# A change to a kernel

A Trainium2 kernel in raw Bass. Each change is traced through the code before it is run; then its result is given, and at the end why.

## The inputs

From the reference program:

~~~python
D_MODEL = 1024
BATCH = 1
SEQ = 1024
DEPTH = 2
DEC_BATCH = 1
DEC_SEQ = 64
PAST_LEN = 512
CHUNK = 64
QBLK = 128
N_A = DEPTH // 2
N_B = DEPTH - N_A
H_A = 8
DK_A = 64
DV_A = 2 * DK_A
QA = H_A * 2 * DK_A
H_B = 16
KV_B = 4
G_B = H_B // KV_B
DH_B = 64
D_FF = 2816
CONV_W = 3
PLE_DIM = 256
N_BUCKETS = 32
MAX_DIST = 128
EPS = 1e-6
NEG = -1e30
kernel_name = "yoco_diffattn_fox_stream_step"
_drawn_inputs = setup_inputs
def setup_inputs(seed: int = 0) -> dict:
    key = jax.random.key(seed)
    ks = jax.random.split(key, 32)
    def nrm(k, shape, scale):
        return jax.random.normal(k, shape, jnp.float32) * scale
    D = D_MODEL
    return {
        'x_prompt': nrm(ks[0], (BATCH, SEQ, D), 1.0),
        'x_sample': nrm(ks[1], (DEC_BATCH, DEC_SEQ, D), 1.0),
        'p_prompt': nrm(ks[2], (DEPTH, BATCH, SEQ, PLE_DIM), 1.0),
        'p_sample': nrm(ks[3], (DEPTH, DEC_BATCH, DEC_SEQ, PLE_DIM), 1.0),
        'cache_a_k': nrm(ks[4], (N_A, DEC_BATCH, H_A, PAST_LEN, 2 * DK_A), 1.0),
        'cache_a_v': nrm(ks[5], (N_A, DEC_BATCH, H_A, PAST_LEN, DV_A), 1.0),
        'cache_b_k': nrm(ks[6], (DEC_BATCH, KV_B, PAST_LEN, DH_B), 1.0),
        'cache_b_v': nrm(ks[7], (DEC_BATCH, KV_B, PAST_LEN, DH_B), 1.0),
        'cache_b_logf': jax.nn.log_sigmoid(nrm(ks[8], (DEC_BATCH, H_B, PAST_LEN), 1.0) + 2.0),
        'state_ffn_conv': nrm(ks[9], (DEPTH, DEC_BATCH, CONV_W - 1, 2 * D_FF), 1.0),
        'attn_norm': 1.0 + nrm(ks[10], (DEPTH, D), 0.01),
        'w_qkv_a': nrm(ks[11], (N_A, D, 3 * QA), D ** -0.5),
        'lambda_qk': nrm(ks[12], (N_A, 4, DK_A), 0.1),
        'subln_a': 1.0 + nrm(ks[13], (N_A, DV_A), 0.01),
        'w_o_a': nrm(ks[14], (N_A, H_A * DV_A, D), (H_A * DV_A) ** -0.5),
        'rel_bias': nrm(ks[15], (N_BUCKETS, H_A), 0.5),
        'kv_norm': 1.0 + nrm(ks[16], (D,), 0.01),
        'w_kvf_b': nrm(ks[17], (D, 2 * KV_B * DH_B + H_B), D ** -0.5),
        'b_f': 2.0 + nrm(ks[18], (H_B,), 0.1),
        'w_q_b': nrm(ks[19], (N_B, D, H_B * DH_B), D ** -0.5),
        'w_o_b': nrm(ks[20], (N_B, H_B * DH_B, D), (H_B * DH_B) ** -0.5),
        'ffn_norm': 1.0 + nrm(ks[21], (DEPTH, D), 0.01),
        'w_ffn_in': nrm(ks[22], (DEPTH, D, 2 * D_FF), D ** -0.5),
        'ffn_conv_w': nrm(ks[23], (DEPTH, CONV_W, 2 * D_FF), CONV_W ** -0.5),
        'ffn_conv_b': nrm(ks[24], (DEPTH, 2 * D_FF), 0.01),
        'w_ffn_out': nrm(ks[25], (DEPTH, D_FF, D), D_FF ** -0.5),
        'ple_norm': 1.0 + nrm(ks[26], (DEPTH, D), 0.01),
        'w_ple_gate': nrm(ks[27], (DEPTH, D, D), D ** -0.5),
        'w_ple_proj': nrm(ks[28], (DEPTH, PLE_DIM, D), PLE_DIM ** -0.5),
        'final_norm': 1.0 + nrm(ks[29], (D,), 0.01),
    }
def setup_inputs(seed=0):
    import zlib
    import numpy as np
    out = dict(_drawn_inputs(seed))
    spreads = {}
    factors = {'cache_b_logf': 28.199,
     'attn_norm': 4.536,
     'subln_a': 7.956,
     'kv_norm': 23.065,
     'ffn_norm': 5.054,
     'ffn_conv_b': 7.19,
     'ple_norm': 64.0,
     'final_norm': 34.438,
     'cache_a_k': 8.0,
     'cache_a_v': 8.0,
     'cache_b_k': 3.498,
     'cache_b_v': 5.118,
     'b_f': 3.295}
    for name, (base, spread) in spreads.items():
        noise = np.random.default_rng([zlib.crc32(name.encode()), seed]).standard_normal(out[name].shape)
        drawn = base * np.exp(spread * noise) if base else spread * noise
        out[name] = __import__('jax').numpy.asarray(drawn.astype(out[name].dtype))
    for name, factor in factors.items():
        out[name] = (out[name] * factor).astype(out[name].dtype)
    return out
~~~

## The kernel

This version passes the check below. Parts that the changes do not touch are left out, as marked.

~~~python
from contextlib import ExitStack
import numpy as np
import concourse.bass as bass
from concourse import mybir
F32 = mybir.dt.float32
F32R = mybir.dt.float32r
ALU = mybir.AluOpType
ACT = mybir.ActivationFunctionType
AX = mybir.AxisListType
P = 128
D = 1024
KT = D // P
TP, TS = 1024, 64
# ... lines 14 to 20 left out
PLE = 256
# ... lines 22 to 24 left out
SEGS = [(0, 384), (384, 384), (768, 320)]
# ... lines 26 to 31 left out
F_ADDS = 6
F_CHUNKS, F_JOBS = 4 + 4 * 5 + 2, 8 + 4 * 5 * 5 + 22
U_KEPT = 12 + 3 * PAIRS
JOB_BANKS = (7, 1, 2, 4, 6, 5, 0, 3)
LAST_BANKS = (7, 4, 6, 5, 3)
# ... lines 37 to 66 left out
ADDS = {"A": 0, "F0": 24, "B": 24 + 24 * F_ADDS, "F1": 48 + 24 * F_ADDS}
GS = {"A": group_starts("A"), "B": group_starts("B")}
NG = {k: v[-1] for k, v in GS.items()}
TILES_A = 72
# ... lines 71 to 74 left out
    kind, s = AT_STEP[t]
# ... lines 76 to 86 left out
    kind, s = TOKENS[t]
# ... lines 88 to 103 left out
TURNED_A = turn_order_a()
# ... lines 105 to 135 left out
def program(nc, x_prompt, x_sample, p_prompt, p_sample, cache_a_k, cache_a_v, cache_b_k, cache_b_v,
# ... lines 137 to 142 left out
    with ctx:
# ... lines 144 to 156 left out
        ident = place(C0, [P, P])
# ... lines 158 to 161 left out
        tail = place(C0 + 976, [P, 176])
# ... lines 163 to 203 left out
        act_hi = place(S0, [P, 2, T], F32R)
        act_lo = place(S0 + 2 * T, [P, 2, T], F32R)
# ... lines 206 to 265 left out
        tail_rows = place(S0 + 8 * T, [88, 2, P])
        ptok = place(S0 + 4 * T, [P, 9, PLE])
# ... lines 268 to 283 left out
        ps = ctx.enter_context(nc.psum_tensor("ps", [P, 8, 512], F32))
# ... lines 285 to 308 left out
        gemm_done, chunk_done = sem("gemm_done"), sem("chunk_done")
# ... lines 310 to 329 left out
        add_done = sem("add_done")
        u_kept, pad_set, conv_step, sig_done = sem("u_kept"), sem("pad_set"), sem("conv_step"), sem("sig_done")
        gated, ff_made, ff_high, ff_low = sem("gated"), sem("ff_made"), sem("ff_high"), sem("ff_low")
        tail_turned, tail_kept, conv_stored = sem("tail_turned"), sem("tail_kept"), sem("conv_stored")
        p_loaded, p_turned, p_high, p_low = sem("p_loaded"), sem("p_turned"), sem("p_high"), sem("p_low")
# ... lines 335 to 388 left out
        def _(sp):
# ... lines 390 to 411 left out
            def qkv_chunk(kind, h):
                n0 = 1024 * (1, 0, 2)[kind] + 128 * h
                raw, loaded = (qkv_raw, qkv_loaded) if h else (first_raw[kind], qkv_first[kind])
# ... lines 415 to 506 left out
            def ffn(l):
                c0, g0 = at[f"F{l}"]
# ... lines 509 to 692 left out
        def _(pool):
# ... lines 694 to 719 left out
            def weigh(c, gain):
# ... lines 721 to 723 left out
                rows = w_raw[slot].rearrange("p (k n) -> p k n", n=P)
# ... lines 725 to 743 left out
            def pair_weights(l, n):
# ... lines 745 to 779 left out
                pool.tensor_tensor(S["S4"][2], S["A12"][2], S["S2"][2], ALU.subtract).then_inc(s_made, 1)
# ... lines 781 to 801 left out
            def split_qkv(kind, h):
# ... lines 803 to 805 left out
                pool.tensor_tensor(qkv_lo[kind], raw, qkv_hi[kind].bitcast(F32), ALU.subtract).then_inc(qkv_split, 1)
            def keys_rest(h, s):
# ... lines 808 to 810 left out
                pool.tensor_tensor(k_lo[:, a:a + w], k_raw[:, 0:w], k_hi[:, a:a + w].bitcast(F32), ALU.subtract).then_inc(k_low, 1)
# ... lines 812 to 814 left out
            def split_output_a(h, s):
# ... lines 816 to 827 left out
                pool.tensor_tensor(lo, o_raw[:, a:a + w], hi.bitcast(F32), ALU.subtract).then_inc(oa_split, 1)
# ... lines 829 to 841 left out
            for n in range(TILES_A + 4):
# ... lines 843 to 847 left out
                job = job_at(n)
# ... lines 849 to 866 left out
            def split_values(i):
# ... lines 868 to 874 left out
                pool.tensor_tensor(v_both[:, :, 64:P], vb_raw, v_both[:, :, 0:64].bitcast(F32), ALU.subtract).then_inc(v_split, 1)
# ... lines 876 to 880 left out
            def split_output(U, s):
# ... lines 882 to 888 left out
                else:
                    pool.wait_ge(chunk_done, cb + 8)
# ... lines 891 to 893 left out
                pool.tensor_tensor(lo, o_rawb[:, a:a + w], hi.bitcast(F32), ALU.subtract).then_inc(o_split, 1)
# ... lines 895 to 903 left out
            for n in range(TILES_B + 1):
# ... lines 905 to 920 left out
                if t == (3 if U < 7 else 1):
                    if U >= 6:
                        pool.wait_ge(w_loaded[c % 2], 16 * (c // 2 + 1))
                        pool.wait_ge(chunk_done, c - 1)
# ... lines 925 to 940 left out
        def _(pe):
# ... lines 942 to 945 left out
            def column_jobs(c, i, per, before=None, first_h=None, segments=(0, 1, 2), first_k=0):
# ... lines 947 to 949 left out
                for s in segments:
# ... lines 951 to 959 left out
                    m.then_inc(gemm_done if s < 2 else chunk_done, 1)
            def row_jobs(c, i, per, hi, lo, freed, jobs_before, always=False, ready=None, banks=4):
                for half in range(2):
                    slot = (c + half) % 2
                    pe.wait_ge(w_split, reg(i, per, c + half + 1))
                    for n in range(4):
                        for s, (a, w) in enumerate(SEGS):
# ... lines 967 to 976 left out
                            m.then_inc(gemm_done if j % 12 < 11 else chunk_done, 1)
# ... lines 978 to 1006 left out
            for b in range(9):
                rows = P if b < 8 else TS
# ... lines 1009 to 1034 left out
            def transposes(srcs, freed, bank, by=t_free):
                if not (isinstance(freed, int) and freed == 0):
                    pe.wait_ge(by, freed)
                for b, src in enumerate(srcs):
                    rows = src.shape[0]
                    m = pe.transpose(ps[:, bank, 128 * b:128 * b + rows], src, ident[0:rows, 0:rows])
                m.then_inc(t_done, 1)
            def bank_kept(i):
                kind, index = TURNED_A[i]
                kept = {"P": t_high, "K": ktok_kept, "V": v_kept, "C": kc_low, "O": ot_kept}[kind]
                pe.wait_ge(kept, index + 1)
# ... lines 1046 to 1054 left out
            def tokens_a(kind, index):
                if kind == "C":
                    pe.wait_ge(kc_loaded, 16 * (index + 1))
# ... lines 1058 to 1061 left out
                pe.wait_ge(rawed, index + 1)
# ... lines 1063 to 1070 left out
            def scores_a(n):
# ... lines 1072 to 1087 left out
                for c0, c1, kh, kl, kc in pieces:
                    for term, (q, k) in enumerate(((q_hi, kh), (q_hi, kl), (q_lo, kh))):
                        for m in range(2):
                            rows = slice(64 * m, 64 * m + 64)
# ... lines 1092 to 1133 left out
            def attention_a():
# ... lines 1135 to 1145 left out
                for n in range(TILES_A + 3):
                    u = n - 2
                    job = job_at(n) if n < TILES_A else None
# ... lines 1149 to 1152 left out
                    if job is not None:
                        qkv_job(job, 0, 4)
# ... lines 1155 to 1160 left out
                    if job is not None:
                        qkv_job(job, 4, KT)
            def project_a():
                for j in range(8):
                    def sum_free(s, j=j):
# ... lines 1166 to 1169 left out
                        else:
                            pe.wait_ge(add_done, 3 * j + s - 2)
# ... lines 1172 to 1175 left out
            def scores_b(n, m):
# ... lines 1177 to 1197 left out
                w = 128 if t < 8 else TS
                pe.matmul(psf[:, 1024 * m + width - w:1024 * m + width], ident_r[:, :], causal_r[:, P - w:P], start=False,
                          stop=True, skip_group_check=True).then_inc(s_done, 1)
            def values_b(k):
# ... lines 1202 to 1208 left out
                for b, (_, vi, r) in enumerate(groups[g]):
# ... lines 1210 to 1224 left out
            def queries_b(U, first, end):
                c = cb + U
                for e in range(first, end):
# ... lines 1228 to 1235 left out
                    if k == KT - 1:
                        mm.then_inc(gemm_done if s < 2 else chunk_done, 1)
            attention_a()
            project_a()
            def ffn(l):
                c0 = at[f"F{l}"][0]
                u0, a0 = U_KEPT * l, ADDS[f"F{l}"]
# ... lines 1243 to 1245 left out
                def first_up(c):
                    first_h = 24 * (1 if l == 0 else 4)
                    for s, (a, n) in enumerate(SEGS):
                        for q in range(2):
# ... lines 1250 to 1256 left out
                            m.then_inc(gemm_done if s < 2 else chunk_done, 1)
# ... lines 1258 to 1300 left out
                def down(j):
                    b, tiles, wide = j % 2, 4 if j < 5 else 2, 2 if j < 5 else 4
                    for job in range(24):
                        h, r = divmod(job, 3 * wide)
# ... lines 1305 to 1309 left out
                        J = 24 * j + job
                        if j == 5:
                            bank = LAST_BANKS[job % 5]
                            pe.wait_ge(add_done, a0 + (J - 4 if job >= 5 else 112 + JOB_BANKS.index(bank) + 1))
                        else:
                            bank = JOB_BANKS[J % 8]
                            if J >= 8:
                                pe.wait_ge(add_done, a0 + J - 7)
# ... lines 1318 to 1321 left out
                            elif J == 5:
                                pe.wait_ge(u_kept, u0 + U_KEPT)
                            elif J == 7:
                                pe.wait_ge(sums_made, SUMS_MADE + 6 * PAIRS * (l + 1))
                        for k in range(tiles):
                            cc = 128 * wide * k + 128 * n
                            if job == 0:
                                pe.wait_ge(ff_low, NFF * l + 4 * j + k + 1)
# ... lines 1330 to 1335 stand in the diff
                for j in range(6):
# ... lines 1337 to 1358 stand in the diff
                for q in range(2):
                    column_jobs(c0 + 2 + q, 0, 0, (lambda s: pe.wait_ge(gate_done, 24 * l + s + 1)) if q else None,
                                None if q else 24 * nn)
                with pe.Fori(0, 2) as i:
                    for q in range(2):
                        column_jobs(c0 + 4 + q, i, 2, lambda s, q=q: pe.wait_ge(gate_done, reg(i, 6, 24 * l + 3 * q + s + 4)))
                column_jobs(c0 + 8, 0, 0, lambda s: pe.wait_ge(gate_done, 24 * l + s + 16))
                last_column_job(c0 + 9, nn + 1, lambda s: pe.wait_ge(gate_done, 24 * l + s + 19))
# ... lines 1367 to 1369 left out
            def turn_tokens(n):
# ... lines 1371 to 1373 left out
                for g in range(3):
                    transposes([kvraw[n % 2][:, a0:a0 + 128] for a0, _ in BLOCKS[4 * g:4 * g + 4]], *freed(KV_TURNS[n] + g))
# ... lines 1376 to 1432 left out
            for j in range(8):
                def sum_free(s, j=j):
# ... lines 1435 to 1437 left out
                    else:
                        pe.wait_ge(add_done, ADDS["B"] + 3 * j + s - 2)
# ... lines 1440 to 1445 left out
            for b, (a0, _) in enumerate(BLOCKS):
                if b % 3 == 0:
                    pe.wait_ge(hn_done, 24 * 6 + KT * (b // 3 + 1))
                for half in range(2):
# ... lines 1450 to 1452 left out
                    for k in range(4):
                        m = pe.transpose(ps[:, 4 + g % 4, 128 * k:128 * k + 128], yb[:, 4 * half + k, a0:a0 + 128], ident[:, :])
                    m.then_inc(y_turned, 1)
        @block.scalar
        def _(act):
            def wait_column_job(c, g, i, per_c, per_g, s):
                if s < 2:
                    act.wait_ge(gemm_done, reg(i, per_g, g + s + 1))
                else:
                    act.wait_ge(chunk_done, reg(i, per_c, c + 1))
            def square(n, k):
                st = n - 1
                if k >= 3:
                    act.wait_ge(acc_done, 6 * st + k - 2)
                act.activation(acc if k == 0 else sq[k % 2], x[:, k, :], ACT.Square).then_inc(sq_done, 1)
            def squares(n, x_sem, x_count, x_step):
                for k in range(KT - 1):
                    act.wait_ge(x_sem, x_count + x_step * (k + 1))
                    square(n, k)
            def square_last(n, s):
# ... lines 1473 to 1481 stand in the diff
                else:
                    act.wait_ge(first_summed, 3 * s + 3)
                act.activation(rstd[:, a:a + w], ps[:, s if n else 4 + s, 0:w], ACT.Ln, bias=eps_mean).then_inc(ln_done, 1)
                act.wait_ge(ln_done, 3 * n + s + 1)
                act.activation(rstd[:, a:a + w], rstd[:, a:a + w], ACT.Exp, scale=-0.5).then_inc(rstd_done, 1)
            def high_step(n, j):
                a, w = SEGS[j // KT]
                act.wait_ge(hn_done, 24 * n + j + 1)
                act.activation(h_hi[:, j % KT, a:a + w], norm_hn(n, j)[:, 0:w], ACT.Copy).then_inc(hh_done, 1)
            def weights_high(c, i):
                slot = c % 2
                act.wait_ge(w_loaded[slot], reg(i, 96, 16 * (c // 2 + 1)))
                act.wait_ge(chunk_done, reg(i, 12, c - 1))
                act.activation(w_hi[slot], w_raw[slot], ACT.Copy).then_inc(w_high_act, 1)
            def norm_high(n):
                for j in range(1, 24):
                    if j == 3 and n in (1, 4):
                        weights_high(at["F0" if n == 1 else "F1"][0] + 1, 0)
                    if j in (2, 5):
                        root(n, (0, 2, 5).index(j))
                    high_step(n, j)
            def norm_first(n, adds):
                act.wait_ge(add_done, adds - 2)
                square_last(n, 0)
                root(n, 0)
                act.wait_ge(add_done, adds - 1)
                square_last(n, 1)
                high_step(n, 0)
                act.wait_ge(add_done, adds)
                square_last(n, 2)
            def load_tokens(b):
# ... lines 1513 to 1517 left out
                else:
                    act.dma_start(xtok[8][0:TS, :], x_sample[0]).then_inc(tok_loaded[5], 16)
            act.dma_start(ident, c_ident).then_inc(ident_loaded, 16)
# ... lines 1521 to 1530 left out
            def bias_rows_kept():
                act.wait_ge(consts_loaded, 96)
                act.activation(causal_r, causal_in, ACT.Copy).then_inc(setup_a, 1)
                act.wait_ge(ident_loaded, 16)
                act.activation(ident_r, ident, ACT.Copy).then_inc(setup_a, 1)
                act.wait_ge(rel_made, 1)
                act.activation(rel_rows, ps[0:8, 7, 0:RELW], ACT.Copy).then_inc(rel_copied, 1)
            def qkv_weights_high(kind, h):
# ... lines 1539 to 1544 left out
                act.activation(qkv_hi[kind], qkv_raw if h else first_raw[kind], ACT.Copy).then_inc(qkv_high, 1)
            for g in range(18):
                b, half = divmod(g, 2)
                n = P if b < 8 else TS
# ... lines 1549 to 1559 left out
            def first_high(steps):
                for j in steps:
                    if j in (0, 2, 5):
                        root(0, (0, 2, 5).index(j))
# ... lines 1564 to 1567 left out
                    act.activation(h_hi[:, j % KT, a:a + w], first_hn(j)[:, 0:w], ACT.Copy).then_inc(hh_done, 1)
# ... lines 1569 to 1571 left out
            def probabilities_kept(n):
                for g, blocks in enumerate(groups_of("A", n % 9)):
# ... lines 1574 to 1579 left out
                    act.activation(aT[:, k % 2, 0:w], ps[:, 4 + i % 2, 0:w], ACT.Copy).then_inc(t_high, 1)
            def exponentials_a(n, m):
                t = n % 9
                w = 128 * (t + 1) if t < 8 else PAST + TS
# ... lines 1584 to 1595 left out
            def job_kept(kind, h, s):
# ... lines 1597 to 1600 left out
                if kind == "K":
                    act.activation(k_hi[:, a:a + w], src, ACT.Copy).then_inc(k_high, 1)
# ... lines 1603 to 1605 left out
                    act.activation(k_raw[:, 0:w], src, ACT.Copy).then_inc(k_rawed, 1)
                elif kind == "Q":
                    act.activation(q_hi[:, a:a + w], src, ACT.Copy, scale=0.125).then_inc(q_high, 1)
                else:
                    if i:
                        act.wait_ge(t_done, SLOT_A["V", i - 1] + 1)
                    act.activation(v_raw[:, 0:w], src, ACT.Copy).then_inc(v_rawed, 1)
            def cached_keys_high(h):
                i = SLOT_A["C", h]
                act.wait_ge(t_done, i + 1)
                act.activation(kc_hi, ps[:, 4 + i % 2, 0:PAST], ACT.Copy).then_inc(kc_high, 1)
            def queries_high(U, s, bank):
# ... lines 1618 to 1622 left out
                for m in range(2):
                    q = act.activation(q_both[0:64, m, a:a + w], ps[64 * m:64 * m + 64, bank, 0:w], ACT.Copy, scale=0.125)
                q.then_inc(q_high, 1)
            def high_b(k):
# ... lines 1627 to 1631 left out
                act.activation(bT_hi[:, k % 2, 0:w], ps[:, 4 + k % 2, 0:w], ACT.Copy).then_inc(t_high, 1)
# ... lines 1633 to 1637 left out
            def output_top(n):
# ... lines 1639 to 1642 left out
                act.activation(o_top[r:r + 64, :, :].rearrange("p m q -> p (m q)"), ps[0:64, 6, 0:256], ACT.Copy).then_inc(o_half, 1)
            act.preload_act_table_set("natural_log_exp_and_others")
# ... lines 1645 to 1662 left out
            def ffn(l):
                c0, g0 = at[f"F{l}"]
                u0, f0 = NU * l, NFF * l
                S = slots[l]
                def combined_high(k):
                    made = 12 * l + 3 * k
                    for i, t in enumerate((0, 2, 1)):
                        act.wait_ge(comb_made, COMB_MADE + made + i + 1)
                        act.activation(t_hi[t][:, k, :], t_raw[t][:, k, :], ACT.Copy).then_inc(comb_high, 1)
                def fourth_high(k):
                    act.wait_ge(comb_hn, COMB_HN + 4 * l + k + 1)
                    if k >= 2:
                        act.wait_ge(gemm_done, g0 + 8)
                    act.activation(t4_hi[k], t4_sum[l][k], ACT.Copy).then_inc(fourth_made, 1)
# ... lines 1677 to 1686 left out
                def block_high(name):
                    act.activation(S[name][0], S[name][2], ACT.Copy).then_inc(blk_high, 1)
# ... lines 1689 to 1694 left out
                def last_segment(ub, bank):
                    act.activation(ub[:, 2 + 768:2 + 1024], ps[:, bank, 0:256], ACT.Copy)
                    act.activation(ub[:, 1028:1028 + TS], ps[:, bank, 256:320], ACT.Copy).then_inc(u_kept, 1)
# ... lines 1698 to 1705 left out
                def tile_high(j, k):
# ... lines 1707 to 1712 left out
                    else:
                        act.wait_ge(chunk_done, c0 + 4 + 4 * (j - 1))
                    act.activation(h_hi[:, 4 * b + k, :], ff_raw[b][:, k, :] if j else ff_first[:, k, :], ACT.Copy).then_inc(ff_high, 1)
                def kept(q, s):
# ... lines 1717 to 1722 left out
                    if q < 2 and s < 2:
                        act.wait_ge(gemm_done, g0 + 2 * s + q + 1)
                    else:
                        wait_column_job(c0 + q, g0 + 2 * q, 0, 0, 0, s)
                    if s < 2:
                        act.activation(ub[:, 2 + a:2 + a + w], ps[:, bank, 0:w], ACT.Copy).then_inc(u_kept, 1)
                    else:
                        last_segment(ub, bank)
                def first_copied(n):
# ... lines 1732 to 1735 left out
                    act.activation(p1_sum, ps[:, 0, 0:384], ACT.Copy).then_inc(p1_kept, 1)
                def pair(n):
# ... lines 1738 to 1766 left out
                    act.activation(ubuf[0][:, 2:386], ps[:, 0, 0:384], ACT.Copy).then_inc(u_kept, 1)
# ... lines 1768 to 1783 left out
                act.preload_act_table_set("sigmoid_and_others")
# ... lines 1785 to 1810 left out
                act.wait_ge(blk_done, BLK_DONE + 8 * (PAIRS * (l + 1) - 1) + 8)
                weights_high(c0 + 5, 0)
                first_tap(u0 + NU - 1, NFF - 1, 0)
                sigmoid(NFF - 1, u0 + NU - 1)
                for c in range(c0 + 6, c0 + F_CHUNKS):
                    j, h = divmod(c - c0 - 6, 4)
                    if j < 4 or j == 4 and h < 2:
                        tile_high(j + 1, h)
# ... lines 1819 to 1842 stand in the diff
                        act.wait_ge(gemm_done, g0 + 11 * half + j % 12 + 1)
# ... lines 1844 to 1849 stand in the diff
                    w = SEGS[s][1]
                    wait_column_job(c0 + 2 + k, g0 + 22 + 2 * k, 0, 0, 0, s)
                    if k:
                        act.wait_ge(gated_pj, 24 * l + 3 * k + s - 2)
                    act.activation(gate[:, s, 0:w], ps[:, s, 0:w], ACT.Sigmoid).then_inc(gate_done, 1)
                for k in range(KT - 1):
                    for s in range(3):
                        gate_kept(k, s)
                    if k:
                        act.wait_ge(ple_added, 24 * l + 3 * k)
                        square(n + 1, k - 1)
                act.wait_ge(ple_added, 24 * l + 21)
                square(n + 1, KT - 2)
# ... lines 1863 to 1866 left out
                root(n + 1, 0)
# ... lines 1868 to 1877 left out
            squares(1, add_done, 0, 3)
# ... lines 1879 to 1897 left out
            def keys_high(p):
                act.wait_ge(kvf_kept, 3 * p + 6)
                act.wait_ge(kk_stored, 32 * p)
                act.activation(kk_hi[:, 0:TP], kvraw[p][:, 0:TP], ACT.Copy).then_inc(kk_high, 1)
                act.activation(kk_hi[:, TP + PAST:NK], kvraw[p][:, TP:T], ACT.Copy).then_inc(kk_high, 1)
            def cached_high(p):
                k = KV_TURNS[p] + 3
                act.wait_ge(t_done, len(TURNED_A) + k + 1)
                act.activation(kk_hi[:, TP:TP + PAST], ps[:, 4 + k % 2, 0:PAST], ACT.Copy).then_inc(kk_high, 1)
            ck, gk = at["K"]
            def keep_kv(n, segments):
                for s in segments:
# ... lines 1910 to 1914 left out
                    act.activation(kvraw[n % 2][:, a:a + w], ps[:, s, 0:w], ACT.Copy).then_inc(kvf_kept, 1)
# ... lines 1916 to 1931 left out
            act.activation(c_first[:, 0:TP], fb[0][:, 0:TP], ACT.Copy, scale=-1.0).then_inc(c_high, 1)
            act.activation(c_first[:, TP:NK], fb[3][:, 0:PAST + TS], ACT.Copy, scale=-1.0).then_inc(c_high, 1)
# ... lines 1934 to 1936 left out
            for m in range(2):
                act.activation(q_pick[64:P, m, :], pick[64:P, m:m + 1].broadcast_to([64, T]), ACT.Copy).then_inc(picked, 1)
# ... lines 1939 to 1966 left out
            squares(4, add_done, ADDS["B"], 3)
            norm_first(4, ADDS["B"] + 24)
# ... lines 1969 to 1971 left out
            for s in (1, 2):
                root(6, s)
            for b in range(9):
# ... lines 1975 to 1977 left out
                act.activation(ytok[b % 4][:, 512:1024], ps[:, 4 + (2 * b + 1) % 4, :], ACT.Copy).then_inc(y_kept_a, 1)
                act.wait_ge(y_kept_a, b + 1)
                act.wait_ge(y_kept_v, b + 1)
                dst, rows = (y_p[0, 128 * b:128 * b + 128, :], slice(0, P)) if b < 8 else (y_s[0], slice(64, P))
                act.dma_start(dst, ytok[b % 4][rows, :]).then_inc(y_stored[b % 4], 16)
            for s in range(4):
                act.wait_ge(y_stored[s], 48 if s == 0 else 32)
            act.wait_ge(conv_stored, 64)
        @block.vector
        def _(dve):
            def wait_column_job(c, g, i, per_c, per_g, s):
                if s < 2:
                    dve.wait_ge(gemm_done, reg(i, per_g, g + s + 1))
                else:
                    dve.wait_ge(chunk_done, reg(i, per_c, c + 1))
            def add_rows(c, g, i, per_c, per_g, between, banks):
                for j in range(24):
                    half = j // 12
                    if j % 12 < 11:
                        dve.wait_ge(gemm_done, reg(i, per_g, g + 11 * half + j % 12 + 1))
                    else:
                        dve.wait_ge(chunk_done, reg(i, per_c, c + half + 1))
                    a, w = SEGS[j % 3]
                    xs = x[:, j // 3, a:a + w]
                    dve.tensor_tensor(xs, xs, ps[:, banks[j % len(banks)], 0:w], ALU.add).then_inc(add_done, 1)
                    if between is not None:
                        between(j)
# ... lines 2005 to 2010 left out
            def squares_between(n, last):
                def between(job):
                    if job == last or (job % 3 == 1 and 7 <= job < 22):
                        add_squares(n, job // 3 - 1)
                return between
            def normalise(n, last=False, steps=range(24)):
                st, col = n, NORMS[n]
                def low(j):
                    k, (a, w) = j % KT, SEGS[j // KT]
                    dve.wait_ge(hh_done, 24 * n + j + 1)
                    dve.tensor_tensor(h_lo[:, k, a:a + w], norm_hn(n, j)[:, 0:w], h_hi[:, k, a:a + w].bitcast(F32),
                                      ALU.subtract).then_inc(hl_done, 1)
# ... lines 2023 to 2064 left out
            def first_normalised(steps):
                def low(j):
                    k, (a, w) = j % KT, SEGS[j // KT]
                    dve.wait_ge(hh_done, j + 1)
                    dve.tensor_tensor(h_lo[:, k, a:a + w], first_hn(j)[:, 0:w], h_hi[:, k, a:a + w].bitcast(F32),
                                      ALU.subtract).then_inc(hl_done, 1)
# ... lines 2071 to 2084 left out
            dve.tensor_tensor(nlam, lexp[:, 1:2], lexp[:, 0:1], ALU.subtract).then_inc(setup_v, 1)
            dve.wait_ge(setup_v, 4)
            dve.tensor_scalar(nlam, nlam, LAM_INIT, None, ALU.subtract).then_inc(setup_v, 1)
# ... lines 2088 to 2134 left out
            def tokens_kept(kind, index):
                i = SLOT_A[kind, index]
                src = ps[:, 4 + i % 2, :]
                if kind == "C":
                    dve.wait_ge(kc_high, index + 1)
                    dve.tensor_tensor(kc_lo, src, kc_hi.bitcast(F32), ALU.subtract).then_inc(kc_low, 1)
# ... lines 2141 to 2147 left out
            def queries_low_a(h, s):
# ... lines 2149 to 2151 left out
                dve.scalar_tensor_tensor(q_lo[:, a:a + w], ps[:, j if j < 3 else 7, 0:w], 0.125, q_hi[:, a:a + w].bitcast(F32),
                                         ALU.mult, ALU.subtract).then_inc(qkv_kept, 1)
            def queries_low(U, s, bank):
                a, w = SEGS[s]
                dve.wait_ge(q_high, 24 + 3 * U + s + 1)
                for m in range(2):
                    q = dve.scalar_tensor_tensor(q_both[64:P, m, a:a + w], ps[64 * m:64 * m + 64, bank, 0:w], 0.125,
                                                 q_both[0:64, m, a:a + w].bitcast(F32), ALU.mult, ALU.subtract)
                q.then_inc(qkv_kept, 1)
            def low_b(k):
# ... lines 2162 to 2164 left out
                dve.tensor_tensor(bT_lo[:, k % 2, 0:w], ps[:, 4 + k % 2, 0:w], bT_hi[:, k % 2, 0:w].bitcast(F32),
                                  ALU.subtract).then_inc(t_free, 1)
# ... lines 2167 to 2189 left out
            for n in range(TILES_A + 3):
# ... lines 2191 to 2207 left out
                job = job_at(n) if n < TILES_A else None
                if job is not None and job[0] == "Q":
                    queries_low_a(job[1], job[2])
                if n < 3:
                    first_normalised(range(16 + 3 * n, min(19 + 3 * n, 24)))
            def add_columns(c0, g0, n):
                between = squares_between(n, 21)
                for j in range(24):
                    a, w = SEGS[j % 3]
                    wait_column_job(c0 + j // 3, g0 + 2 * (j // 3), 0, 0, 0, j % 3)
                    dve.tensor_tensor(x[:, j // 3, a:a + w], x[:, j // 3, a:a + w], ps[:, j % 3, 0:w], ALU.add).then_inc(add_done, 1)
                    between(j)
# ... lines 2220 to 2223 left out
            def ffn(l):
                c0, g0 = at[f"F{l}"]
# ... lines 2226 to 2230 left out
                def combined_fourth(k):
# ... lines 2232 to 2234 left out
                    dve.tensor_tensor(t4_sum[l][k], t4_raw[k], t_raw[1][:, k, :], ALU.subtract).then_inc(comb_hn, 1)
                def combined_low(k):
                    done = 12 * l + 3 * k
                    for i, t in enumerate((0, 2, 1)):
                        dve.wait_ge(comb_high, COMB_HIGH + done + i + 1)
                        dve.tensor_tensor(t_lo[t][:, k, :], t_raw[t][:, k, :], t_hi[t][:, k, :].bitcast(F32),
                                          ALU.subtract).then_inc(comb_low, 1)
                def fourth_low(k):
                    dve.wait_ge(fourth_made, FOURTH_MADE + 4 * l + k + 1)
                    dve.tensor_tensor(t4_lo[k], t4_sum[l][k], t4_hi[k].bitcast(F32), ALU.subtract).then_inc(comb_low, 1)
                def tile_low(j, k):
                    b = j % 2
                    dve.wait_ge(ff_high, f0 + 4 * j + k + 1)
                    dve.tensor_tensor(h_lo[:, 4 * b + k, :], ff_raw[b][:, k, :] if j else ff_first[:, k, :], h_hi[:, 4 * b + k, :].bitcast(F32),
                                      ALU.subtract).then_inc(ff_low, 1)
                def padded(unit, t, kind, ready, sums=0):
# ... lines 2251 to 2257 left out
                    for part, a in ((0, TP), (1, T + 2)):
                        dve.tensor_scalar(two_columns(tail, n + 88 * part), ub[:, a:a + 2], 1.0, None,
# ... lines 2260 to 2292 left out
                def last_low(n):
# ... lines 2294 to 2297 left out
                    dve.tensor_tensor(lo, raw, hi.bitcast(F32), ALU.subtract).then_inc(sums_made, 1)
# ... lines 2299 to 2317 left out
                def add_tiles(j, jobs=range(24)):
                    for job in jobs:
                        h, r = divmod(job, 6)
                        c, g = c0 + 4 + 4 * j + h, g0 + 8 + 20 * j + 5 * h
                        if r < 5:
                            dve.wait_ge(gemm_done, g + r + 1)
                        else:
                            dve.wait_ge(chunk_done, c + 1)
                        a, w = SEGS[job % 3]
                        xs = x[:, job // 3, a:a + w]
                        dve.tensor_tensor(xs, xs, ps[:, JOB_BANKS[(24 * j + job) % 8], 0:w], ALU.add).then_inc(add_done, 1)
                        if job % 6 == 3 and (j < 4 or job < 12):
# ... lines 2330 to 2350 left out
                padded(u0 + 3, 1, 1, 12)
                last_low(0)
                tapped(u0 + 3, 1, 1)
                gate_tile(1, u0 + 3)
                for n in range(PAIRS):
                    pair(n)
                gate_half(PAIRS - 1)
# ... lines 2358 to 2374 stand in the diff
                def sums(i, first=False, last=False):
                    for q in range(2):
                        for s, (a, w) in enumerate(SEGS):
                            if last and q and s == 1:
                                add_squares(n + 1, KT - 2)
                            if last and q and s == 2:
                                normalise(n + 1, l == 1, range(2))
# ... lines 2382 to 2400 left out
            for s, (a, w) in enumerate(SEGS):
                wait_column_job(ck, gk, 0, 0, 0, s)
                dve.tensor_scalar(fb[0][:, a:a + w], ps[0:16, s, 0:w], bf_col, None, ALU.add).then_inc(kvf_kept, 1)
            def keys_low(n):
                dve.wait_ge(kk_high, 3 * n + 2)
                for d, k0, w in ((0, 0, TP), (TP, TP + PAST, TS)):
                    dve.tensor_tensor(kk_lo[:, k0:k0 + w], kvraw[n][:, d:d + w], kk_hi[:, k0:k0 + w].bitcast(F32),
                                      ALU.subtract).then_inc(kk_low, 1)
            def keep_turned(n):
# ... lines 2410 to 2415 left out
                if n < 2:
                    k = KV_TURNS[n] + 3
                    dve.wait_ge(kk_high, 3 * n + 3)
                    dve.tensor_tensor(kk_lo[:, TP:TP + PAST], ps[:, 4 + k % 2, 0:PAST], kk_hi[:, TP:TP + PAST].bitcast(F32),
                                      ALU.subtract).then_inc(t_free, 1)
# ... lines 2421 to 2427 left out
            dve.tensor_scalar(fb[1], fb[3], 1.0, None, ALU.subtract).then_inc(lf_step_v, 1)
            step(3)
            dve.scalar_tensor_tensor(fb[5], fb[1], 0.0, fb[1], ALU.is_equal, ALU.add).then_inc(lf_step_v, 1)
            dve.tensor_tensor(pick[:, 0:2], ident[:, 64:66], ident[:, 66:68], ALU.add).then_inc(pick_made, 1)
# ... lines 2432 to 2446 left out
            dve.scalar_tensor_tensor(fb[5], fb[0], 0.0, fb[5], ALU.min, ALU.subtract).then_inc(lf_step_v, 1)
            step(10)
            dve.tensor_copy(lcat[:, PAST:PAST + TS], fb[5][:, TP:T]).then_inc(lf_step_v, 1)
# ... lines 2450 to 2453 left out
            dve.tensor_tensor_scan(fb[3][:, 0:PAST + TS], one[0:16].broadcast_to([16, PAST + TS]), lcat, 0.0, ALU.mult,
# ... lines 2455 to 2460 left out
            dve.scalar_tensor_tensor(c_second[:, 0:TP], fb[0][:, 0:TP], -1.0, c_first[:, 0:TP].bitcast(F32), ALU.mult,
                                     ALU.subtract).then_inc(c_low, 1)
            dve.scalar_tensor_tensor(c_second[:, TP:NK], fb[3][:, 0:PAST + TS], -1.0, c_first[:, TP:NK].bitcast(F32),
                                     ALU.mult, ALU.subtract).then_inc(c_low, 1)
# ... lines 2465 to 2506 left out
def head_rows(dram, head, blocks):
    v = dram[bass.ds(head, 1)].rearrange("a t d -> (a t) d")
    if v.shape[0] == TS:
# ... lines 2510 to 2517 left out
_OUTS = [(1, TP, D), (1, TS, D), (1, 1, HA, TP, P), (1, 1, HA, TP, P), (1, KVB, TP, DHB), (1, KVB, TP, DHB),
         (1, HB, TP), (2, 1, 2, 2 * DFF), (1, 1, HA, TS, P), (1, 1, HA, TS, P), (1, KVB, TS, DHB),
         (1, KVB, TS, DHB), (1, HB, TS), (2, 1, 2, 2 * DFF)]
# ... lines 2521 to 2529 left out
def kernel(**inputs):
# ... lines 2531 to 2539 left out
    for n, shape in enumerate(_OUTS):
# ... lines 2541 to 2544 left out
~~~

## The check

Each version is built for the chip and then run in the instruction-level simulator with its race detector on. The run must end, and the outputs must be finite and agree with the reference within bounds. A version can fail by a data race, a semaphore race, a deadlock, NaN or inf, wrong values, a read of memory that it has not written, or a refusal by the build. The simulator fills memory that was never written with NaN and refuses most reads of bytes that still belong to an earlier tile.

## Change 1, to the kernel above

~~~diff
--- before.py
+++ after.py
@@ -1330,6 +1330,20 @@
                             m = three(ps[:, bank, 0:w], w_hi[c % 2][:, cc:cc + 128], w_lo[c % 2][:, cc:cc + 128],
                                       h_hi[:, 4 * b + k, a:a + w], h_lo[:, 4 * b + k, a:a + w], k == 0, k == tiles - 1)
                         m.then_inc(gemm_done if r < 3 * wide - 1 else chunk_done, 1)
+                        if j == 5 and job in (1, 7):
+                            turn_layer_tokens(job // 6)
+                def turn_layer_tokens(k):
+                    if k == 0:
+                        pe.wait_ge(p_loaded, 32 * (l + 1))
+                        pe.wait_ge(add_done, a0 + 112 + JOB_BANKS.index(0) + 1)
+                    else:
+                        pe.wait_ge(p_low, 6 * l + 3)
+                    for s in range(3):
+                        for b in range(3):
+                            rows = P if 3 * s + b < 8 else TS
+                            m = pe.transpose(ps[:, s, 128 * b:128 * b + rows], ptok[0:rows, 3 * s + b, 128 * k:128 * k + 128],
+                                             ident[0:rows, 0:rows])
+                        m.then_inc(p_turned, 1)
                 first_up(c0)
                 for n in range(PAIRS):
                     pair(n)
@@ -1337,22 +1351,14 @@
                     down(j)
                 pe.wait_ge(tail_set, 2 * NU * (l + 1))
                 pe.wait_ge(u_kept, U_KEPT * (l + 1))
+                pe.wait_ge(add_done, a0 + 24 * F_ADDS - 4)
                 for kind in range(2):
-                    pe.transpose(ps[0:88, kind, 0:P], tail[:, 88 * kind:88 * kind + 88], ident[:, :]).then_inc(tail_turned, 1)
+                    pe.transpose(ps[0:88, 3, 128 * kind:128 * kind + 128], tail[:, 88 * kind:88 * kind + 88],
+                                 ident[:, :]).then_inc(tail_turned, 1)
             def ple(l):
                 c0 = at[f"P{l}"][0]
                 nn = 2 if l == 0 else 5
-                pe.wait_ge(p_loaded, 32 * (l + 1))
-                pe.wait_ge(tail_kept, 2 * (l + 1))
                 pe.wait_ge(add_done, ADDS[f"F{l}"] + 24 * F_ADDS)
-                for k in range(2):
-                    for s in range(3):
-                        j = 3 * k + s
-                        for b in range(3):
-                            rows = P if 3 * s + b < 8 else TS
-                            m = pe.transpose(ps[:, j, 128 * b:128 * b + rows], ptok[0:rows, 3 * s + b, 128 * k:128 * k + 128],
-                                             ident[0:rows, 0:rows])
-                        m.then_inc(p_turned, 1)
                 pe.wait_ge(p_low, 6 * (l + 1))
                 norm(nn)
                 row_jobs(c0, 0, 0, act_hi, act_lo, pj_kept, lambda k: 24 * l + k)
@@ -1473,9 +1479,9 @@
                 a, w = SEGS[s]
                 act.wait_ge(acc_done, 6 * (n - 1) + 5)
                 act.activation(sq[1][:, a:a + w], x[:, KT - 1, a:a + w], ACT.Square).then_inc(sq_last, 1)
-            def root(n, s):
+            def root(n, s, loaded=False):
                 a, w = SEGS[s]
-                if s == 0:
+                if s == 0 and not loaded:
                     act.preload_act_table_set("natural_log_exp_and_others")
                 if n:
                     act.wait_ge(mean_done, 3 * (n - 1) + s + 1)
@@ -1819,24 +1825,27 @@
                     weights_high(c, 0)
             def ple(l, n):
                 c0, g0 = at[f"P{l}"]
-                act.wait_ge(chunk_done, c0 - 2)
                 act.wait_ge(ff_low, NFF * (l + 1))
                 act.dma_start(ptok[:, 0:8, :], p_prompt[l, 0].rearrange("(b p) d -> p b d", p=P)).then_inc(p_loaded, 16)
                 act.dma_start(ptok[0:TS, 8, :], p_sample[l, 0]).then_inc(p_loaded, 16)
-                squares(n, add_done, ADDS[f"F{l}"] + 24 * (F_ADDS - 1), 3)
+                def layer_tokens_high(k):
+                    for s, (a, w) in enumerate(SEGS):
+                        act.wait_ge(p_turned, 6 * l + 3 * k + s + 1)
+                        act.activation(act_hi[:, k, a:a + w], ps[:, s, 0:w], ACT.Copy).then_inc(p_high, 1)
+                for k in range(KT - 1):
+                    if k in (1, 3):
+                        layer_tokens_high(k // 2)
+                    act.wait_ge(add_done, ADDS[f"F{l}"] + 24 * (F_ADDS - 1) + 3 * (k + 1))
+                    square(n, k)
+                act.preload_act_table_set("natural_log_exp_and_others")
                 act.wait_ge(add_done, ADDS[f"F{l}"] + 24 * F_ADDS)
                 for s in range(3):
                     square_last(n, s)
+                for s in range(3):
+                    root(n, s, True)
                 for r, dram in enumerate((conv_p, conv_s)):
                     act.wait_ge(tail_kept, 2 * l + r + 1)
                     act.dma_start(dram[l, 0].rearrange("r (n p) -> (r n) p", p=P), tail_rows[:, r, :]).then_inc(conv_stored, 16)
-                for k in range(2):
-                    for s, (a, w) in enumerate(SEGS):
-                        act.wait_ge(p_turned, 6 * l + 3 * k + s + 1)
-                        act.activation(act_hi[:, k, a:a + w], ps[:, 3 * k + s, 0:w], ACT.Copy).then_inc(p_high, 1)
-                act.wait_ge(conv_stored, 32 * (l + 1))
-                for s in range(3):
-                    root(n, s)
                 for j in range(24):
                     half = j // 12
                     if j % 12 < 11:
@@ -1844,6 +1853,8 @@
                     else:
                         act.wait_ge(chunk_done, c0 + half + 1)
                     a, w = SEGS[j % 3]
+                    if j == 12:
+                        act.wait_ge(conv_stored, 32 * (l + 1))
                     act.activation(pj[:, j // 3, a:a + w], ps[:, 4 + j % 4, 0:w], ACT.Copy).then_inc(pj_kept, 1)
                     high_step(n, j)
                 def gate_kept(k, s):
@@ -2358,17 +2369,22 @@
                 add_tiles(0, range(4, 24))
                 for j in range(1, 5):
                     add_tiles(j)
-                add_rows(c0 + 24, g0 + 108, 0, 0, 0, squares_between(2 + 3 * l, 22), LAST_BANKS)
+                def layer_tokens_low(k):
+                    for s, (a, w) in enumerate(SEGS):
+                        dve.wait_ge(p_high, 6 * l + 3 * k + s + 1)
+                        dve.tensor_tensor(act_lo[:, k, a:a + w], ps[:, s, 0:w], act_hi[:, k, a:a + w].bitcast(F32),
+                                          ALU.subtract).then_inc(p_low, 1)
+                add_squared = squares_between(2 + 3 * l, 22)
+                def between(job):
+                    add_squared(job)
+                    if job in (4, 10):
+                        layer_tokens_low(job // 6)
+                add_rows(c0 + 24, g0 + 108, 0, 0, 0, between, LAST_BANKS)
+                dve.wait_ge(tail_turned, 2 * l + 2)
                 for kind in range(2):
-                    dve.wait_ge(tail_turned, 2 * l + kind + 1)
-                    dve.tensor_copy(tail_rows[:, kind, :], ps[0:88, kind, 0:P]).then_inc(tail_kept, 1)
+                    dve.tensor_copy(tail_rows[:, kind, :], ps[0:88, 3, 128 * kind:128 * kind + 128]).then_inc(tail_kept, 1)
             def ple(l, n):
                 c0, g0 = at[f"P{l}"]
-                for k in range(2):
-                    for s, (a, w) in enumerate(SEGS):
-                        dve.wait_ge(p_high, 6 * l + 3 * k + s + 1)
-                        dve.tensor_tensor(act_lo[:, k, a:a + w], ps[:, 3 * k + s, 0:w],
-                                          act_hi[:, k, a:a + w].bitcast(F32), ALU.subtract).then_inc(p_low, 1)
                 normalise(n)
                 dve.wait_ge(pj_kept, 24 * (l + 1))
                 st = n
~~~

### Trace

1. Hunks in order.
- PE `down`: after jobs 1 and 7 of `j == 5`, `turn_layer_tokens(0/1)` transposes `ptok` into banks 0..2, with waits on `p_loaded`, `add_done` and `p_low`, and increments of `p_turned`.
- PE end of `ffn`: a new `add_done` wait; both tail transposes go into bank 3 (formerly banks 0 and 1).
- PE `ple`: the old token transposes and the `p_loaded` and `tail_kept` waits go.
- ACT `root`: a `loaded` flag.
- ACT `ple`: the `chunk_done, c0 - 2` wait goes; token copies to `act_hi` move between the squares; the table preload and the roots move earlier.
- ACT `ple` loop: the `conv_stored` wait moves to `j == 12`.
- DVE: `act_lo` subtractions move into `add_rows` after jobs 4 and 10; tail copies read bank 3 after `tail_turned, 2 * l + 2`.

2. Banks 0..2 at the first token transposes. `JOB_BANKS = (7, 1, 2, 4, 6, 5, 0, 3)`, and `down(4)` ends with J = 112..119. Bank 1 is J 113, bank 2 is J 114, bank 0 is J 118. The new wait is `a0 + 112 + JOB_BANKS.index(0) + 1` = a0 + 119, met when J 118 has been added. DVE adds in order, so banks 1 and 2 are also drained. `down(5)` itself uses `LAST_BANKS = (7, 4, 6, 5, 3)`, so no accumulation shares banks 0..2. Each transpose call comes after the job's `m.then_inc`, with no group open in those banks.

3. Shapes. `job // 6` gives 0 for job 1 and 1 for job 7. For s = 2 the blocks are 6, 7, 8 with 128, 128 and 64 rows, 320 columns, equal to `SEGS[2]`. The identity is sliced to `rows`. `turn_layer_tokens` is defined after `down` but before `down(5)` is called, so the name resolves.

4. Does dropping `act.wait_ge(chunk_done, c0 - 2)` let the `ptok` DMA start early? With `F_CHUNKS` = 26, and P following F in the chunk numbering (the `at` table is not printed), c0(P) - 2 = c0(F) + 24. The ACT loop in `ffn` runs c up to c0(F) + 25 and ends each trip with `weights_high(c, 0)`, which contains `act.wait_ge(chunk_done, ... c - 1)` = c0(F) + 24. The same engine has already met that value, and `ff_low, NFF * (l + 1)` remains. The DMA starts no earlier.

5. Does PE waiting inside `down(5)` on `p_loaded` make a cycle? The load needs chunk_done c0(F) + 24, which is the end of `down(4)`, and all 22 `ff_low` increments, which DVE makes within `add_tiles`. Neither needs a `down(5)` job. Both DMAs give 16 and PE waits for the full 32, as the Trainium skill on DMA requires for landed data. No cycle.

6. The three-engine handshake, counted relative to a0.
- PE: jobs 0 and 1, then p_turned 1..3.
- ACT: `square(n, 0)` needs add_done 123 (jobs 0..2); then `layer_tokens_high(0)` needs p_turned 3 and gives p_high 1..3.
- DVE: jobs 0..4, then `layer_tokens_low(0)` needs p_high 3 and gives p_low 3. PE jobs 2..4 need add_done at most 120, from `down(4)`, so they run.
- PE: jobs 5, 6 and 7 need add_done 121, 122, 123; then `p_low, 6 * l + 3`.
- ACT: `square(n, 1)` needs 126. DVE's job 5 follows its token work, and PE issued job 5 before the second transposes.

7. Second half. DVE after job 7 runs `add_squares(n, 1)`, needing ACT's square 1, which needs only jobs 0..5. ACT `square(n, 2)` needs 129, jobs 0..8. PE job 8 follows the second transposes, whose p_low 3 is already given. At k = 3 ACT needs p_turned 6 and gives p_high 6. DVE after job 10 first runs `add_squares(n, 2)`, needing square 2, already possible, then waits for p_high 6. ACT `square(n, 3)` waits for acc_done 6·st + 1, given after job 7. Job 13 then adds square 3. Last: square 6 needs add_done 141 and acc_done 6·st + 4, the latter given after job 16; job 22 adds it. The chain advances throughout.

8. Reuse of banks 0..2 by the k = 1 transposes. `p_low, 6 * l + 3` follows DVE's reads of all three banks, and each such read follows ACT's by `p_high`. ACT and DVE are never on one bank together: DVE reads bank s only after p_high s + 1, while ACT is on a later bank. PE increments `p_turned` on the last of three transposes, and the Trainium skill on TensorE states that matmuls complete in program order. No collision is left.

9. Tail transposes in bank 3. `LAST_BANKS` gives bank 3 to jobs 4, 9, 14 and 19; job 19 added means a0 + 140. The wait is `a0 + 24 * F_ADDS - 4` = a0 + 140, exact. DVE waits for both transposes before reading either, so PE does not write while DVE reads. Columns 0..127 and 128..255 are disjoint. A later transpose clears written-bits, not data, as the Trainium skill on PSUM states, so the first result survives.

10. The removed `tail_kept` wait in PE `ple`: what protects banks? `norm` feeds `root`, which reads `ps[:, s ...]`, banks 0..2; those are free after `p_low, 6 * (l + 1)`. `row_jobs` output is read at `ps[:, 4 + j % 4]`, and `add_done` a0 + 144 is still waited for. Bank 3 is not touched there; gate jobs read banks 0..2. Any later bank 3 writer is behind `pj_kept`, whose ACT producer has waited on `tail_kept`. Ordered.

11. Early roots. ACT needs `mean_done`, from PE's `norm`, which follows the tail transposes and p_low 6; neither depends on later ACT work. DVE does the tail copies before `normalise(n)`, so ACT's `tail_kept` waits are met even while DVE waits for the roots. `ln_done` counts `3 * n + s + 1` keep their order. The preload precedes `square_last`; Square and Copy also run under that set elsewhere, as in `norm_first`.

12. Does moving the `conv_stored` wait expose `tail_rows`? `tail_rows = place(S0 + 8 * T, ...)` holds 256 words. The placement of `pj` is left out. The wait stands before the first write of `pj[:, 4, ...]`, which fits a `pj` of eight rows of T beginning at S0 + 4T: row 4 begins exactly at S0 + 8T, and rows 0..3 cover the consumed `ptok`. The buffer behind `norm_hn` is also unprinted; it is live while `pj` is being filled, so under that layout it cannot share these bytes. No printed line shows a conflict. PE needs `pj_kept` only up to 12 before row job 16, and ACT's wait needs only a DMA, so no deadlock follows.

13. `act_hi` and `act_lo` now fill during `down(5)`. They occupy S0..S0 + 4T. PE reads `h_hi`, `h_lo`, `w_hi`, `w_lo`; DVE uses `x`, `acc`, `sq`. The old order wrote `act_hi` and `act_lo` before PE's `norm` had consumed its square sums, so the sum buffers that `norm` reads were already separate. FFN raw tiles are finished by the `ff_low` wait. Aliases of the remaining buffers are left out, and `h_hi` was also written by `normalise` while `act_hi` was live, so that pair is separate. `row_jobs` reads them after p_low 6.

14. Weighing. The handshake in steps 6 and 7 closes for both layers, since the new counts scale by 6l, 32(l + 1) and a0. The riskiest new access is the token transpose into banks 0..2 during `down(5)`, closed by `add_done, a0 + 112 + JOB_BANKS.index(0) + 1` and then `p_low, 6 * l + 3`. The remaining doubt is unprinted placement around S0 + 8T. The forecast is a pass.

Verdict before the run: it passes the check (chance of passing: 84 in 100).

### Result

The version passed the check. It also gave the right result on a Trainium2 chip.

## Why change 1 passed

A near version failed with a data race:

~~~text
PsumBankConflict: PSUM bank conflict (core 0): DVE READ(ps) and the earlier PE WRITE(ps) both use PSUM bank 3, partitions 0-31, and nothing orders them: the earlier instruction is PE instruction #8534 and engine DVE is only synchronized with PE instructions through #8533.
Prior Instruction I-13743 :  PE Matmult out=[dt.float32@ps_set+1664:[[4096, 88], [1, 128]]] in=[dt.float32@t10_58_set:[[128, 128], [1, 128]], dt.float32@t16_64_set+88:[[176, 128], [1, 88]]] start_tensor_calc=True stop_tensor_calc=True is_transpose=True tile_size=(128, 128) tile_position=(0, 0)  update:S[tail_turned]++1
[cut]
~~~

From that version to this one:

~~~diff
--- before.py
+++ after.py
@@ -2381,6 +2381,6 @@
                         layer_tokens_low(job // 6)
                 add_rows(c0 + 24, g0 + 108, 0, 0, 0, between, LAST_BANKS)
+                dve.wait_ge(tail_turned, 2 * l + 2)
                 for kind in range(2):
-                    dve.wait_ge(tail_turned, 2 * l + kind + 1)
                     dve.tensor_copy(tail_rows[:, kind, :], ps[0:88, 3, 128 * kind:128 * kind + 128]).then_inc(tail_kept, 1)
             def ple(l, n):
~~~

The change packs both tail transposes into one bank: `ps[0:88, 3, 128 * kind:128 * kind + 128]`. Their columns are disjoint, but the bank is shared, so DVE copying the first result while PE writes the second is the easiest break. `dve.wait_ge(tail_turned, 2 * l + 2)`, placed ahead of the copy loop, prevents it: each layer's two transposes give two increments, so DVE reads only after both have completed.

The near version waited inside the loop with `2 * l + kind + 1`. Its first copy then needed only the first transpose. The message shows this: the PE write is `ps_set+1664`, which is 3 * 512 + 128, column 128 of bank 3, and DVE "is only synchronized with PE instructions through #8533", while that write is #8534. The rule is the PSUM page's: PE and DVE on one bank and quadrant at once collide, whichever columns they touch; the message names bank 3, partitions 0-31.

Before the change the same per-`kind` wait was safe because the transposes went to `ps[0:88, kind, 0:P]`, two different banks.

On the PE side, `add_done, a0 + 24 * F_ADDS - 4` is a0 + 140, the count after job 19, the last of `down(5)` in bank 3.

The trace in hindsight. The forecast was right. Step 9 decided it: "DVE waits for both transposes before reading either, so PE does not write while DVE reads", which is exactly what the near version lacked. Its count also holds: bank 3 serves jobs 4, 9, 14 and 19, and a0 + 120 + 20 is a0 + 140. Step 2's a0 + 119 recounts as 112 + 6 + 1.

Two details in the trace are wrong, though no conclusion turns on them. Step 5 says that DVE makes all 22 `ff_low` increments within `add_tiles`. The first four must come before it, because job 0 of `down(0)` waits for them and `add_tiles` waits for that job; they need no `down(5)` job either. Step 13 says that `normalise` writes `h_hi`; the printed writer is ACT's `high_step`, which the old code also ran while `act_hi` was live. Step 12 rested on the unprinted placement of `pj`, step 13 on unprinted aliases, and step 4 on the unprinted `at` table; the run raises no fault in any of them. Step 10's "Any later bank 3 writer is behind `pj_kept`" also leaned on left-out code; the pass shows no conflict there.

To carry over. When two PE outputs that had separate PSUM banks are packed into one bank and quadrant, check that the reader on another engine waits for the last write there, or that PE waits for the reader before that write, even if the columns are disjoint.
